# A change to a kernel

A Trainium2 kernel in Tile for eight cores. Each change is traced through the code before it is run; then its result is given, and at the end why.

## The inputs

From the reference program:

~~~python
D_MODEL = 2048
BATCH = 1
SEQ = 1024
DEPTH = 1
N_META = 16
MIX_WIDTH = D_MODEL
CONV_HEADS = 8
CONV_CH = MIX_WIDTH // 2
CONV_K = 31
POOL_WINDOWS = (2, 4, 8, 16)
POOL_GROUPS = len(POOL_WINDOWS)
POOL_CH = MIX_WIDTH - CONV_CH
POOL_GROUP_CH = POOL_CH // POOL_GROUPS
IN_COLS = 2 * CONV_CH + POOL_CH
N_EXPERT_GROUPS = 4
EXPERTS_PER_GROUP = 8
N_EXPERTS = N_EXPERT_GROUPS * EXPERTS_PER_GROUP
TOP_K = 2
EXPERT_HIDDEN = D_MODEL // 4
EXPERT_BLOCK = 128
DEEPNORM_ALPHA = (2.0 * DEPTH) ** 0.25
DEEPNORM_BETA = (8.0 * DEPTH) ** -0.25
LN_EPS = 1e-5
kernel_name = "hymba_conformer_pool_hmoe_deepnorm"
_first_inputs = setup_float32
_narrow_inputs = setup_float32
~~~

The reference program's inputs, by name, type and shape, before any split over the cores:

~~~text
x: bfloat16 [1, 1024, 2048]
meta_tokens: bfloat16 [16, 2048]
ln_in_g: bfloat16 [2048]
ln_in_b: bfloat16 [2048]
w_in: bfloat16 [1, 2048, 3072]
b_in: bfloat16 [1, 3072]
conv_w: bfloat16 [1, 31, 1, 1024]
conv_b: bfloat16 [1, 1024]
conv_ln_g: bfloat16 [1, 1024]
conv_ln_b: bfloat16 [1, 1024]
pool_w: bfloat16 [1, 4, 256, 256]
pool_b: bfloat16 [1, 4, 256]
pool_scale: bfloat16 [1, 1024]
w_out: bfloat16 [1, 2048, 2048]
b_out: bfloat16 [1, 2048]
ln_mix_g: bfloat16 [1, 2048]
ln_mix_b: bfloat16 [1, 2048]
router_group_w: bfloat16 [1, 2048, 4]
router_group_b: bfloat16 [1, 4]
router_expert_w: bfloat16 [1, 2048, 32]
router_expert_b: bfloat16 [1, 32]
w_gate: bfloat16 [1, 32, 2048, 512]
w_up: bfloat16 [1, 32, 2048, 512]
w_down: bfloat16 [1, 32, 512, 2048]
ln_ffn_g: bfloat16 [1, 2048]
ln_ffn_b: bfloat16 [1, 2048]
~~~

## The kernel

This version passes the check below. Parts that the changes do not touch are left out, as marked.

~~~python
import concourse.bass as bass
import concourse.tile as tile
from concourse import mybir
BF = mybir.dt.bfloat16
F32 = mybir.dt.float32
I32 = mybir.dt.int32
U32 = mybir.dt.uint32
ACT = mybir.ActivationFunctionType
ALU = mybir.AluOpType
GROUPS = [list(range(8))]
ALPHA = 2.0 ** 0.25
EPS = 1e-5
HALO = 30
NT = 512 + HALO
ND = 14
def input_shard_spec():
    cg = ("core_b", "hbm")
    return {
        "conv_w": (None, None, None, cg),
        "conv_b": (None, cg),
        "pool_w": (None, cg, None, None),
        "pool_b": (None, cg, None),
        "pool_scale": (None, cg),
    }
def bcast(ap, axis, n):
    v = ap.unsqueeze(axis)
    shape = list(v.shape)
    shape[axis] = n
    return v.to_broadcast(shape)
def kernel(tc, ins, outs):
    nc = tc.nc
    out = outs[0]
    pid = nc.partition_id()
    half = pid // 4
    cg = pid % 4
    dram = tc.tile_pool(name="dram", bufs=1, space=bass.MemoryType.DRAM)
    arena_p = tc.tile_pool(name="arena", bufs=1)
    keep_p = tc.tile_pool(name="keep", bufs=1)
    with dram as dr, arena_p as arena, keep_p as keep:
        K = 1024
        def at(shape, dt, name, off):
            return arena.tile(shape, dt, name=name, offset=off)
        hall = [dr.tile([1024, 1024], BF, name=f"hall{i}") for i in range(2)]
        ET = mybir.EngineType
        def after(inst, first, sync=True):
            cls = mybir.DependencyClass.Sync if sync else mybir.DependencyClass.NoSync
            tc.add_manual_dep(inst.ins, first.ins.name, mybir.DependencyInfo(cls, mybir.DependencyReason.DATA), reason="kernel order")
        xt = [at([128, 2048], BF, f"x{i}", 64 * K + 4 * K * i) for i in range(4)]
        hx = at([32, 2, 2048], BF, "hx", 132 * K)
        nc.vector.memset(hx[:, 0, :], 0.0)
        nc.scalar.dma_start(out=hx[14:30, 0, :], in_=ins["meta_tokens"][:, :])
        nc.scalar.dma_start(out=hx[0:30, 1, :], in_=ins["x"][0, 482:512, :])
        for i in range(4):
            nc.sync.dma_start(out=xt[i][:], in_=ins["x"][0, bass.ds(half * 512 + i * 128, 128), :])
        w_in = at([128, 3, 16, 256], BF, "w_in", 80 * K)
        def load_w_in():
            for j in (1, 0, 2):
                for q in range(2):
                    nc.sync.dma_start(
                        out=w_in[:, j, q * 8:(q + 1) * 8, :],
                        in_=ins["w_in"][0, q * 1024:(q + 1) * 1024, bass.ds(cg * 256 + j * 1024, 256)].rearrange("(k p) c -> p k c", p=128),
                    )
        S = {}
        def slot(i):
            S[i] = at([128, 8192], BF, f"slot{i}", 16 * i * K)
        def load(nm, e, i, dep=None):
            k = 4 if nm == "w_down" else 16
            v = S[i][:].rearrange("p (k f) -> p k f", k=k)
            hk = k // 2
            src = ins[nm][0, bass.ds(pid + 8 * e, 1)].rearrange("o (k p) f -> p (o k) f", p=128)
            for z in range(2):
                dma = nc.sync.dma_start(out=v[:, z * hk:(z + 1) * hk, :], in_=src[:, z * hk:(z + 1) * hk, :])
                if dep is not None:
                    after(dma, dep)
            return v
        def load_half(nm, e, i, z, dep):
            v = S[i][:].rearrange("p (k f) -> p k f", k=16)
            src = ins[nm][0, bass.ds(pid + 8 * e, 1)].rearrange("o (k p) f -> p (o k) f", p=128)
            dma = nc.sync.dma_start(out=v[:, z * 8:(z + 1) * 8, :], in_=src[:, z * 8:(z + 1) * 8, :])
            if dep is not None:
                after(dma, dep)
            return v
        wg, wu, wd = [None] * 4, [None] * 4, [None] * 4
        ident = keep.tile([128, 128], BF, name="ident")
        nc.gpsimd.memset(ident[:], 1.0)
        nc.gpsimd.affine_select(out=ident[:], in_=ident[:], pattern=[[1, 128]], compare_op=ALU.is_equal, fill=0.0, base=0, channel_multiplier=-1)
        identf = keep.tile([128, 128], F32, name="identf")
        nc.vector.tensor_copy(identf[:], ident[:])
        ones = keep.tile([128, 128], BF, name="ones")
        nc.vector.memset(ones[:], 1.0)
        upper = keep.tile([128, 128], BF, name="upper")
        nc.gpsimd.affine_select(out=upper[:], in_=ones[:], pattern=[[1, 128]], compare_op=ALU.is_gt, fill=0.0, base=0, channel_multiplier=-1)
        mhalf = keep.tile([128, 1], F32, name="mhalf")
        nc.vector.memset(mhalf[:], -0.5)
        it256 = keep.tile([128, 256], BF, name="it256")
        nc.gpsimd.iota(it256[:], pattern=[[1, 256]], base=0, channel_multiplier=0, allow_small_or_imprecise_dtypes=True)
        itx = keep.tile([128, 32], F32, name="itx")
        nc.gpsimd.iota(itx[:].rearrange("p (a b) -> p a b", a=8), pattern=[[1, 8], [8, 4]], base=0, channel_multiplier=0, allow_small_or_imprecise_dtypes=True)
        iR = keep.tile([128, 8], F32, name="iR")
        nc.gpsimd.iota(iR[:], pattern=[[1, 8]], base=0, channel_multiplier=0, allow_small_or_imprecise_dtypes=True)
        iP = keep.tile([128, 1], F32, name="iP")
        nc.gpsimd.iota(iP[:], pattern=[[0, 1]], base=0, channel_multiplier=1, allow_small_or_imprecise_dtypes=True)
        tab = keep.tile([128, 8], F32, name="tab")
        for g in range(4):
            nc.vector.memset(tab[:, g:g + 1], 1.0 / (2 << g))
            nc.vector.memset(tab[:, g + 4:g + 5], 1.0 / (2 << g))
        tab2 = keep.tile([128, 8], F32, name="tab2")
        nc.vector.memset(tab2[:, 0:4], 0.0)
        nc.vector.memset(tab2[:, 4:8], 1.0)
        invw = keep.tile([128, 1], F32, name="invw")
        nc.vector.tensor_copy(invw[:], tab[:, bass.ds(pid, 1)])
        mpad = keep.tile([128, 1], F32, name="mpad")
        nc.vector.tensor_copy(mpad[:], tab2[:, bass.ds(pid, 1)])
        h1 = keep.tile([128, 2048], BF, name="h1")
        own = keep.tile([128, 8], F32, name="own")
        pows = []
        def rstd_of(pool, var, n, tag):
            r = pool.tile([128, 1], F32, name="rstd" + tag)
            t = pool.tile([128, 1], F32, name="vare" + tag)
            nc.vector.tensor_scalar(out=t[:n], in0=var, scalar1=EPS, scalar2=None, op0=ALU.add)
            pows.append(nc.gpsimd.tensor_tensor(out=r[:n], in0=t[:n], in1=mhalf[:n, 0:1], op=ALU.pow))
            return r
        def ln_stats(pool, src, n, tag):
            st = pool.tile([128, 4, 6], F32, name="st" + tag)
            for c in range(4):
                nc.vector.bn_stats(out=st[:n, c, :], in_=src[:n, c * 512:(c + 1) * 512])
            mv = pool.tile([128, 2], F32, name="mv" + tag)
            nc.vector.bn_aggr(out=mv[:n], in_=st[:n])
            return mv, rstd_of(pool, mv[:n, 1:2], n, tag)
        def ln_stats_act(pool, src, junk, tag):
            s12 = pool.tile([128, 2], F32, name="s12" + tag)
            nc.scalar.activation(junk, src[:], ACT.Identity, accum_out=s12[:, 0:1])
            nc.scalar.activation(junk, src[:], ACT.Square, accum_out=s12[:, 1:2])
            mv = pool.tile([128, 2], F32, name="mv" + tag)
            nc.vector.tensor_scalar(out=mv[:], in0=s12[:], scalar1=1.0 / 2048, scalar2=None, op0=ALU.mult)
            m2 = pool.tile([128, 1], F32, name="m2" + tag)
            nc.vector.tensor_mul(m2[:], mv[:, 0:1], mv[:, 0:1])
            nc.vector.tensor_tensor(out=mv[:, 1:2], in0=mv[:, 1:2], in1=m2[:], op=ALU.subtract)
            nc.vector.tensor_scalar(out=mv[:, 1:2], in0=mv[:, 1:2], scalar1=0.0, scalar2=None, op0=ALU.max)
            return mv, rstd_of(pool, mv[:, 1:2], 128, tag)
        with tc.tile_pool(name="pa", bufs=1) as pa:
            rows = pa.tile([64, 128], BF, name="rows")
            nc.vector.memset(rows[:], 0.0)
            r0 = 0
            vec = {}
            def addrows(name, ap, n):
                nonlocal r0
                nc.sync.dma_start(out=rows[r0:r0 + n, :], in_=ap.rearrange("(n p) -> n p", p=128))
                vec[name] = r0
                r0 += n
            addrows("lig", ins["ln_in_g"][:], 16)
            addrows("lib", ins["ln_in_b"][:], 16)
            for j, nm in enumerate(("ba", "bg", "bu")):
                nc.sync.dma_start(out=rows[r0:r0 + 2, :], in_=ins["b_in"][0, bass.ds(cg * 256 + j * 1024, 256)].rearrange("(n p) -> n p", p=128))
                vec[nm] = r0
                r0 += 2
# ... lines 157 to 161 left out
            cw = pa.tile([32, 256], BF, name="cw")
            nc.sync.dma_start(out=cw[0:31, :], in_=ins["conv_w"][0, :, 0, :])
            pw = pa.tile([128, 2, 256], BF, name="pw")
            nc.sync.dma_start(out=pw[:], in_=ins["pool_w"][0, 0].rearrange("(k p) e -> p k e", p=128))
            load_w_in()
            rw = pa.tile([128, 16, 36], BF, name="rw")
            with nc.allow_non_contiguous_dma("router weights"):
                nc.sync.dma_start(out=rw[:, :, 0:4], in_=ins["router_group_w"][0].rearrange("(k p) g -> p k g", p=128))
            nc.sync.dma_start(out=rw[:, :, 4:36], in_=ins["router_expert_w"][0].rearrange("(k p) g -> p k g", p=128))
            rb = pa.tile([128, 36], BF, name="rb")
            nc.sync.dma_start(out=rb[:, 0:4], in_=ins["router_group_b"][0:1, :].to_broadcast([128, 4]))
            nc.sync.dma_start(out=rb[:, 4:36], in_=ins["router_expert_b"][0:1, :].to_broadcast([128, 32]))
            vr = keep.tile([8, 2048], BF, name="vr")
            for i, ap in enumerate((ins["ln_in_g"][:].unsqueeze(0), ins["ln_in_b"][:].unsqueeze(0), ins["b_out"][0:1, :], ins["ln_mix_g"][0:1, :],
                                    ins["ln_mix_b"][0:1, :], ins["ln_ffn_g"][0:1, :], ins["ln_ffn_b"][0:1, :])):
                nc.sync.dma_start(out=vr[i:i + 1, :], in_=ap)
            nc.sync.dma_start(out=vr[7:8, :], in_=ins["ln_ffn_b"][0:1, :])
            xo = at([128, 2048], BF, "xo", 148 * K)
            nc.sync.dma_start(out=xo[0:64, :], in_=ins["x"][0, bass.ds(pid * 64, 64), :])
            nc.sync.dma_start(out=xo[64:128, :], in_=ins["x"][0, bass.ds(pid * 64 + 512, 64), :])
            for i in range(4):
                slot(i)
            lgi = at([128, 2048], BF, "lgi", 132 * K)
            nc.sync.dma_start(out=lgi[:], in_=ins["ln_in_g"][:].unsqueeze(0).to_broadcast([128, 2048]))
            wg[0] = load("w_gate", 0, 0)
            wu[0] = load("w_up", 0, 1)
            cols = keep.tile([128, 64], F32, name="cols")
            cwT = pa.tile([128, 2, 32], BF, name="cwT")
            cwTf = pa.tile([128, 2, 32], F32, name="cwTf")
            psA = tc.tile_pool(name="psA", bufs=2, space=bass.MemoryType.PSUM)
            with psA as ps:
                hsel = at([32, 2048], BF, "hsel", 140 * K)
                junk = at([128, 2048], BF, "junk", 144 * K)
                nc.scalar.copy(hsel[:30].unsqueeze(1), hx[:30, bass.ds(half, 1), :])
                srcs = [(xt[0], 128, 0), (hsel, 30, 0), (xt[1], 128, 0), (xt[2], 128, 1), (xt[3], 128, 1)]
# ... lines 197 to 202 left out
                tp0 = ps.tile([128, 64], BF, name="tp0", tag="tp")
                nc.tensor.transpose(tp0[:], rows[:], ident[:64, :64])
                nc.vector.tensor_copy(cols[:], tp0[:])
                for ct in range(2):
                    tp1 = ps.tile([128, 32], BF, name="tp1", tag="tp")
# ... lines 208 to 210 left out
                warm = ps.tile([128, 512], F32, name="warm", tag="c")
                for i in range(24):
                    nc.tensor.matmul(warm[:], lhsT=ident[:], rhs=xt[0][:, 0:512], start=True, stop=True)
                def col(name, i=0):
                    return cols[:, vec[name] + i:vec[name] + i + 1]
                pbs = pa.tile([128, 2], F32, name="pbs")
                nc.vector.tensor_mul(pbs[:], cols[:, vec["pb"]:vec["pb"] + 2], cols[:, vec["ps"]:vec["ps"] + 2])
                hT = at([128, 16, NT], BF, "hT", 104 * K)
                NA = 286
                NH = NT // 2
                def turn_in(kts, late):
                    for kt in kts:
                        tp = ps.tile([128, NA], BF, name="tpx", tag="tp")
                        ks = slice(kt * 128, (kt + 1) * 128)
                        if late:
                            cut, base = slice(NA, NT), 0
                        else:
                            cut, base = slice(0, NA), 30
                            nc.tensor.transpose(tp[:, 0:30], hsel[:30, ks], ident[:30, :30])
                        for i in range(2):
                            nc.tensor.transpose(tp[:, base + i * 128:base + 128 + i * 128], xt[2 * late + i][:, ks], ident[:])
                        n = cut.stop - cut.start
                        if kt % 2 == 0:
                            nc.scalar.activation(hT[:, kt, cut], tp[:, :n], ACT.Identity, bias=col("lib", kt), scale=col("lig", kt))
                        else:
                            nc.vector.tensor_scalar(out=hT[:, kt, cut], in0=tp[:, :n], scalar1=col("lig", kt), scalar2=col("lib", kt), op0=ALU.mult, op1=ALU.add)
                def proj_half(p, j, ct, s):
                    for kt in range(16):
                        nc.tensor.matmul(p[:, s, :NH], lhsT=w_in[:, j, kt, ct * 128:(ct + 1) * 128],
                                         rhs=hT[:, kt, s * NH:(s + 1) * NH], start=(kt == 0), stop=(kt == 15))
                def proj(j, ct):
                    p = ps.tile([128, 2, 512], F32, name="pj", tag="big")
                    for s in range(2):
                        proj_half(p, j, ct, s)
                    return p
                turn_in(range(16), 0)
                pg0 = ps.tile([128, 2, 512], F32, name="pj", tag="big")
                proj_half(pg0, 1, 0, 0)
                turn_in(range(16), 1)
                proj_half(pg0, 1, 0, 1)
                diag = at([128, 2, 31 - ND, 128], BF, "diag", 121 * K)
                for ct in range(2):
                    dg = nc.gpsimd.tensor_tensor(
# ... lines 254 to 257 left out
                sel = pa.tile([8, 9, 128], BF, name="sel")
                self_ = keep.tile([8, 2, 128], BF, name="self_")
# ... lines 260 to 265 left out
                nc.vector.tensor_add(sel[:, 7, :], sel[:, 7, :], sel[:, 2, :])
                res = at([128, 2048], F32, "res", 152 * K)
                def residual():
                    mvo, rso = ln_stats_act(pa, xo, junk[:], "o")
                    ro = pa.tile([128, 2], F32, name="ro")
                    nc.vector.tensor_scalar(out=ro[:, 0:1], in0=rso[:], scalar1=ALPHA, scalar2=None, op0=ALU.mult)
                    nc.vector.scalar_tensor_tensor(out=ro[:, 1:2], in0=mvo[:, 0:1], scalar=-1.0, in1=ro[:, 0:1], op0=ALU.mult, op1=ALU.mult)
                    nc.scalar.activation(res[:], xo[:], ACT.Identity, bias=ro[:, 1:2], scale=ro[:, 0:1])
                    nc.gpsimd.tensor_tensor(out=res[:], in0=res[:], in1=lgi[:], op=ALU.mult)
                wo = [None] * 4
                def load_wo(q, off, dep=None, zs=(0, 1)):
                    if 0 in zs:
                        wo[q] = at([128, 4, 2048], BF, f"wo{q}", off * K)
                    for z in zs:
                        dma = nc.sync.dma_start(out=wo[q][:, 2 * z:2 * z + 2, :], in_=ins["w_out"][0, q * 512 + z * 256:q * 512 + (z + 1) * 256, :].rearrange("(k p) c -> p k c", p=128))
                        if dep is not None:
                            after(dma, dep)
                load_wo(2, 64)
                wg[1] = load("w_gate", 1, 2)
                send = pa.tile([128, 8, 4, 64], BF, name="send")
                d = pa.tile([128, 2, 512], BF, name="d")
                onesf = pa.tile([128, NT], BF, name="onesf")
# ... lines 288 to 290 left out
                for ct in range(2):
                    pg = proj(1, ct) if ct else pg0
                    sig = pa.tile([128, 2, NH], BF, name="sig")
                    nc.scalar.activation(sig[:], pg[:, :, :NH], ACT.Sigmoid, bias=col("bg", ct))
                    pv = proj(0, ct)
                    v = pa.tile([128, NT], BF, name=f"v{ct}")
                    nc.vector.scalar_tensor_tensor(out=v[:].rearrange("p (a b) -> p a b", a=2), in0=pv[:, :, :NH], scalar=col("ba", ct), in1=sig[:], op0=ALU.add, op1=ALU.mult)
                    nc.vector.tensor_scalar(out=v[:, 0:14], in0=v[:, 0:14], scalar1=mpad[:], scalar2=None, op0=ALU.mult)
                    acc = pa.tile([128, 512], F32, name=f"acc{ct}", tag=f"t2{ct}")
# ... lines 300 to 306 left out
                for ct in range(2):
                    pu = proj(2, ct)
                    u = pa.tile([128, NT], F32, name="u")
                    nc.scalar.activation(u[:].rearrange("p (a b) -> p a b", a=2), pu[:, :, :NH], ACT.Identity, bias=col("bu", ct))
                    cs = pa.tile([128, NT + 1], F32, name="cs")
                    nc.vector.memset(cs[:, 0:1], 0.0)
                    nc.vector.tensor_tensor_scan(out=cs[:, 1:NT + 1], data0=onesf[:], data1=u[:], initial=0.0, op0=ALU.mult, op1=ALU.add)
                    win = pa.tile([128, 512], F32, name="win", tag="t2a")
                    nc.gpsimd.tensor_tensor(out=win[:], in0=cs[:, 31:543], in1=cs[:, bass.ds(31 - wwin, 512)], op=ALU.subtract)
                    nc.vector.scalar_tensor_tensor(out=d[:, ct, :], in0=win[:], scalar=invw[:], in1=u[:, 30:], op0=ALU.mult, op1=ALU.subtract)
                dm = pa.tile([1, 8], F32, name="dm")
                nc.scalar.activation(dm[:, 0:1], u[0:1, 0:1], ACT.Sqrt, scale=0.0)
                for ct in range(2):
                    pc = ps.tile([128, 512], F32, name="pc", tag="c")
# ... lines 321 to 323 left out
                for et in range(2):
                    pp = ps.tile([128, 512], F32, name="pp", tag="c")
                    for ct in range(2):
                        nc.tensor.matmul(pp[:], lhsT=pw[:, ct, et * 128:(et + 1) * 128], rhs=d[:, ct, :], start=(ct == 0), stop=(ct == 1))
                    nc.scalar.activation(send[:, :, 2 + et, :], pp[:].rearrange("p (s t) -> p s t", s=8), ACT.Identity, bias=pbs[:, et:et + 1], scale=col("ps", et))
            load_wo(3, 80)
            load_wo(0, 96, zs=(0,))
            recv = pa.tile([128, 8, 4, 64], BF, name="recv")
            with tc.collective(replica_groups=GROUPS, shared_outs=[recv[:]], sems=1) as cc:
                (s0,) = cc.sems
                inc = cc.remote_dma_broadcast_einops(recv[:], send[:], remote_sem=s0, rearrange="R p S c t -> S p R c t")
                cc.wait_inc(s0, inc, acquire=[recv[:]])
            psB = tc.tile_pool(name="psB", bufs=1, space=bass.MemoryType.PSUM, reuse_waits="tile")
            with psB as ps:
                mixg = at([128, 2048], BF, "mixg", 144 * K)
                mixb = at([128, 2048], BF, "mixb", 148 * K)
                pm = [ps.tile([128, 512], F32, name=f"pm{n}") for n in range(4)]
                for n in range(4):
                    sl = slice(n * 512, (n + 1) * 512)
                    for i, dst in ((3, mixg), (4, mixb)):
                        pb_ = ps.tile([128, 512], F32, name="pbv", tag="s", bufs=2)
                        nc.tensor.matmul(pb_[:], lhsT=sel[:, i, :], rhs=vr[:, sl], start=True, stop=True)
                        nc.scalar.copy(dst[:, sl], pb_[:])
                    nc.tensor.matmul(pm[n][:], lhsT=sel[:, 7, :], rhs=vr[:, sl], start=True, stop=False)
                    nc.tensor.matmul(pm[n][:], lhsT=sel[:, 8, :], rhs=vr[:, sl], start=False, stop=False)
                sq = pa.tile([128, 8, 128], BF, name="sq", tag="t21")
                rv = recv[:].rearrange("p r c t -> p r (c t)")
                nc.vector.tensor_mul(sq[:], rv[:, :, 0:128], rv[:, :, 0:128])
                yp = pa.tile([128, 4, 2, 2, 64], BF, name="yp", tag="t2a")
# ... lines 353 to 358 left out
                pst = ps.tile([128, 2, 128], F32, name="pst", tag="s", bufs=2)
# ... lines 360 to 363 left out
                mu = pa.tile([128, 128], F32, name="mu")
                nc.vector.tensor_scalar(out=mu[:], in0=pst[:, 0, :], scalar1=1.0 / 1024, scalar2=None, op0=ALU.mult)
                musq = pa.tile([128, 128], F32, name="musq", tag="m128")
                nc.vector.tensor_mul(musq[:], mu[:], mu[:])
                var = pa.tile([128, 128], F32, name="var")
                nc.vector.scalar_tensor_tensor(out=var[:], in0=pst[:, 1, :], scalar=1.0 / 1024, in1=musq[:], op0=ALU.mult, op1=ALU.subtract)
                nc.vector.tensor_scalar(out=var[:], in0=var[:], scalar1=0.0, scalar2=EPS, op0=ALU.max, op1=ALU.add)
                rsd = pa.tile([128, 128], F32, name="rsd", tag="m128")
                nc.scalar.activation(var[:], var[:], ACT.Sqrt)
                nc.scalar.activation(dm[:, 3:4], var[0:1, 0:1], ACT.Silu, scale=0.0)
                nc.vector.reciprocal(rsd[:], var[:])
                z = at([128, 2, 4, 2, 64], F32, "z", 128 * K)
                for h in range(2):
                    m_b = bcast(bcast(mu[:, h * 64:(h + 1) * 64], 1, 2), 1, 4)
# ... lines 378 to 381 left out
                yc = pa.tile([128, 8, 2, 64], BF, name="yc", tag="t20")
                for kt in range(8):
                    nc.scalar.activation(yc[:, kt], z[:, :, kt // 2, kt % 2, :], ACT.Silu, bias=col("clb", kt), scale=col("clg", kt))
                nc.scalar.activation(dm[:, 1:2], yc[0:1, 7, 0, 0:1], ACT.Exp, scale=0.0)
                for kt in range(8, 16):
                    for n in range(4):
# ... lines 388 to 394 left out
                st = pa.tile([128, 4, 6], F32, name="stm")
                for n in range(4):
                    sl = slice(n * 512, (n + 1) * 512)
                    for kt in range(4, 8):
                        nc.tensor.matmul(pm[n][:], lhsT=yc[:, kt], rhs=wo[1][:, kt % 4, sl], start=False, stop=(kt == 7))
                    nc.vector.tensor_tensor(out=res[:, sl], in0=pm[n][:], in1=res[:, sl], op=ALU.add)
                    nc.vector.bn_stats(out=st[:, n, :], in_=res[:, sl])
                mvm = pa.tile([128, 2], F32, name="mvm")
                nc.vector.bn_aggr(out=mvm[:], in_=st[:])
                rsm = rstd_of(pa, mvm[:, 1:2], 128, "m")
                nmm = pa.tile([128, 1], F32, name="nmm")
                nc.vector.scalar_tensor_tensor(out=nmm[:], in0=mvm[:, 0:1], scalar=-1.0, in1=rsm[:], op0=ALU.mult, op1=ALU.mult)
                nc.scalar.activation(res[:, 1536:2048], res[:, 1536:2048], ACT.Identity, bias=nmm[:], scale=rsm[:])
                h1T = at([128, 16, 128], BF, "h1T", 136 * K)
                def ag_send(cc, sem, q):
                    hv = hall[q][:, :]
                    return cc.remote_dma_broadcast_einops(hv, h1[:, q * 1024:(q + 1) * 1024], remote_sem=sem, repeat="R p f -> S (R p) f")
                hvs = [hall[q][:, :] for q in range(2)]
                for q in range(2):
                    for c in range(2):
                        sl = slice(q * 1024 + c * 512, q * 1024 + (c + 1) * 512)
                        if q == 1 and c == 1:
                            nc.gpsimd.tensor_mul(res[:, sl], res[:, sl], mixg[:, sl])
                            nc.gpsimd.tensor_add(h1[:, sl], res[:, sl], mixb[:, sl])
                            continue
                        nc.vector.scalar_tensor_tensor(out=res[:, sl], in0=res[:, sl], scalar=mvm[:, 0:1], in1=mixg[:, sl], op0=ALU.subtract, op1=ALU.mult)
                        nc.vector.scalar_tensor_tensor(out=h1[:, sl], in0=res[:, sl], scalar=rsm[:], in1=mixb[:, sl], op0=ALU.mult, op1=ALU.add)
                    if q == 0:
                        with tc.collective(replica_groups=GROUPS, shared_outs=[hvs[0]], sems=1) as cc:
                            inc = ag_send(cc, cc.sems[0], 0)
                            cc.wait_inc(cc.sems[0], inc, acquire=[hvs[0]])
                    tq = ps.tile([128, 8, 128], BF, name="tq", bufs=2)
                    for k in range(8):
# ... lines 428 to 430 left out
                plg = ps.tile([128, 36], F32, name="plg", tag="s", bufs=2)
                for kt in range(16):
                    nc.tensor.matmul(plg[:], lhsT=h1T[:, kt, :], rhs=rw[:, kt, :], start=(kt == 0), stop=(kt == 15))
                lg = pa.tile([128, 40], F32, name="lg")
# ... lines 435 to 438 left out
                gm = pa.tile([128, 8], F32, name="gm")
                gi = pa.tile([128, 8], U32, name="gi")
                nc.vector.max(out=gm[:], in_=lg[:, 0:8])
                nc.vector.max_index(out=gi[:], in_max=gm[:], in_values=lg[:, 0:8])
                gif = pa.tile([128, 1], F32, name="gif")
                nc.vector.tensor_copy(gif[:], gi[:, 0:1])
                pen = pa.tile([128, 4], F32, name="pen")
                nc.vector.tensor_scalar(out=pen[:], in0=iR[:, 0:4], scalar1=gif[:], scalar2=-1e30, op0=ALU.not_equal, op1=ALU.mult)
                em = pa.tile([128, 4, 8], F32, name="em")
                nc.vector.tensor_tensor(out=em[:], in0=lg[:, 8:40].rearrange("p (a b) -> p a b", a=4), in1=bcast(pen[:], 2, 8), op=ALU.add)
                emf = em[:].rearrange("p a b -> p (a b)")
                et8 = pa.tile([128, 8], F32, name="et8")
                ei8 = pa.tile([128, 8], U32, name="ei8")
                nc.vector.max(out=et8[:], in_=emf)
                nc.vector.max_index(out=ei8[:], in_max=et8[:], in_values=emf)
                ef = pa.tile([128, 2], F32, name="ef")
                nc.vector.tensor_copy(ef[:], ei8[:, 0:2])
                ngm = pa.tile([128, 2], F32, name="ngm")
                nc.vector.tensor_scalar(out=ngm[:, 0:1], in0=gm[:, 0:1], scalar1=-1.0, scalar2=None, op0=ALU.mult)
                nc.vector.tensor_scalar(out=ngm[:, 1:2], in0=et8[:, 0:1], scalar1=-1.0, scalar2=None, op0=ALU.mult)
                eg = pa.tile([128, 4], F32, name="eg")
                gs = pa.tile([128, 1], F32, name="gs")
                nc.scalar.activation(eg[:], lg[:, 0:4], ACT.Exp, bias=ngm[:, 0:1], accum_out=gs[:])
                p2 = pa.tile([128, 1], F32, name="p2")
                nc.scalar.activation(p2[:], et8[:, 1:2], ACT.Exp, bias=ngm[:, 1:2])
                den = pa.tile([128, 1], F32, name="den")
                nc.vector.scalar_tensor_tensor(out=den[:], in0=p2[:], scalar=1.0, in1=gs[:], op0=ALU.add, op1=ALU.mult)
                g12 = pa.tile([128, 2], F32, name="g12")
                nc.vector.reciprocal(g12[:, 0:1], den[:])
                nc.vector.tensor_mul(g12[:, 1:2], g12[:, 0:1], p2[:])
                G = pa.tile([128, 32], F32, name="G")
                G2 = pa.tile([128, 32], F32, name="G2")
# ... lines 471 to 473 left out
                gsum = pa.tile([128, 8], F32, name="gsum")
                nc.vector.tensor_reduce(out=gsum[:], in_=G[:].rearrange("p (a b) -> p a b", a=8), axis=mybir.AxisListType.X, op=ALU.add)
                pgt = ps.tile([32, 128], F32, name="pgt", tag="s", bufs=2)
                nc.tensor.transpose(pgt[:], G[:], identf[:])
                GT = pa.tile([32, 128], F32, name="GT")
                nc.vector.tensor_copy(GT[:], pgt[:])
                nc.vector.tensor_scalar(out=own[:], in0=gsum[:], scalar1=0.0, scalar2=None, op0=ALU.is_gt)
                nc.scalar.activation(dm[:, 2:3], p2[0:1, :], ACT.Silu, scale=0.0)
                GrT = keep.tile([32, 128], F32, name="GrT")
                with tc.collective(replica_groups=GROUPS, shared_outs=[hvs[1], GrT[:]], sems=2) as cc:
                    s2, s1 = cc.sems
                    inc2 = cc.remote_dma_broadcast_einops(GrT[:], GT[:], remote_sem=s2, rearrange="R (S e) t -> S (R e) t", sizes={"e": 4})
                    inc1 = ag_send(cc, s1, 1)
                    cc.wait_inc(s2, inc2, acquire=[GrT[:]])
                    cc.wait_inc(s1, inc1, acquire=[hvs[1]])
        with tc.tile_pool(name="pb", bufs=1, reuse_waits="tile") as pb, tc.tile_pool(name="psC", bufs=1, space=bass.MemoryType.PSUM, reuse_waits="tile") as ps:
            for i in (6, 7, 8):
                slot(i)
            def small(shape, name, dt=F32):
                return keep.tile(shape, dt, name=name)
            pgr = ps.tile([128, 8, 4], F32, name="pgr", tag="tp", bufs=2)
# ... lines 495 to 499 left out
            ppx = ps.tile([128, 2, 8, 4], F32, name="ppx", tag="tp", bufs=2)
# ... lines 501 to 527 left out
            xT = [pb.tile([128, 16, 256], BF, name=f"xT{e}") if e < 2 else at([128, 16, 256], BF, f"xT{e}", (128 + 8 * e) * K) for e in range(4)]
            hb = pb.tile([128, 4, 4, 256], BF, name="hb")
            rf = small([1, 2, 4], "rf")
            ri = small([1, 2, 4], "ri", I32)
            def counts():
                nc.vector.tensor_scalar(out=rf[:, 0, :], in0=cnt[:], scalar1=1.0, scalar2=256.0, op0=ALU.max, op1=ALU.min)
                nc.vector.tensor_scalar(out=rf[:, 1, :], in0=cnt[:], scalar1=128.0, scalar2=511.0, op0=ALU.is_gt, op1=ALU.mult)
                nc.vector.tensor_scalar(out=rf[:, 1, :], in0=rf[:, 1, :], scalar1=1.0, scalar2=None, op0=ALU.add)
                nc.vector.tensor_copy(ri[:], rf[:])
            def index_set(tag):
                return {"g": small([128, 4, 2], "gidx" + tag, U32), "s": small([128, 4, 2], "sidx" + tag, U32), "w": small([128, 4, 2], "gate" + tag),
                        "ix": small([128, 4, 2, 5], "ix" + tag), "t": small([128, 4, 2], "tok" + tag), "i": small([128, 4, 2], "inv" + tag), "sc": ([], [])}
            def onehot(e):
                return xT[2 + e // 2][:].rearrange("p (z r) c -> p z r c", z=2)[:, e % 2]
            def index(e, p_, d_):
# ... lines 543 to 545 left out
                pix = ps.tile([128, 2, 8], F32, name="pix", tag="tp", bufs=2)
# ... lines 547 to 556 left out
            def gather(e, b, d_, xg):
                for h in range(2):
                    last = nc.gpsimd.indirect_dma_start(out=xg[:, h * 1024:(h + 1) * 1024], out_offset=None, in_=hall[h][:, :],
                                                        in_offset=bass.IndirectOffsetOnAxis(ap=d_["g"][:, e, b:b + 1], axis=0))
                return last
            def turn(e, b, xg):
                for q in range(2):
                    tq = ps.tile([128, 8, 128], BF, name="tq2", tag="tp", bufs=2)
                    for k in range(8):
                        kt = q * 8 + k
                        nc.tensor.transpose(tq[:, k, :], xg[:, kt * 128:(kt + 1) * 128], ident[:])
                    if q:
                        nc.scalar.copy(xT[e][:, q * 8:(q + 1) * 8, b * 128:(b + 1) * 128], tq[:])
                    else:
                        nc.vector.tensor_copy(xT[e][:, q * 8:(q + 1) * 8, b * 128:(b + 1) * 128], tq[:])
            def load_counts():
                sh, sh2 = [], [[], [], [], []]
                _, ns = nc.values_load_multi_w_load_instructions(ri[0:1, 0, :], engines=[ET.PE], min_val=1, max_val=256, skip_runtime_bounds_check_because="clamped to 1..256 above")
                for e in range(4):
                    r = nc.tensor.shape_register(e)
                    nc.tensor.move_shape([r], [[(1, ns[e])]])
                    sh.append(r)
                load_wide(sh2, [(ET.PE, nc.tensor)])
                return sh, sh2
            def load_wide(sh2, engs):
                _, n2s = nc.values_load_multi_w_load_instructions(ri[0:1, 1, :], engines=[t for t, _ in engs], min_val=1, max_val=512, skip_runtime_bounds_check_because="1 or 512 by construction")
                for e in range(4):
                    for _, eng in engs:
                        r = eng.shape_register(4 + e)
                        eng.move_shape([r], [[(1, n2s[e])]])
                        sh2[e].append(r)
            VA = [(ET.DVE, nc.vector), (ET.Activation, nc.scalar)]
            def gate_up(e, sh):
                for m2 in range(2):
                    pp = []
                    for wx in (wg[e], wu[e]):
                        p = ps.tile([128, 2, 256], F32, name="pgu", tag="mm", bufs=6)
# ... lines 594 to 596 left out
                                o, x = p[:, mi, :], xT[e][:, kt, :]
                                if kt:
                                    o, x = o.shape_from_register(sh[e]), x.shape_from_register(sh[e])
                                nc.tensor.matmul(o, lhsT=wx[:, kt, m * 128:(m + 1) * 128], rhs=x, start=(kt == 0), stop=(kt == 15))
                        pp.append(p)
                    sg = pb.tile([128, 2, 256], BF, name="sg", bufs=2)
                    nc.scalar.activation(sg[:], pp[0][:], ACT.Silu)
                    nc.vector.tensor_tensor(out=hb[:, e, 2 * m2:2 * m2 + 2, :], in0=pp[1][:], in1=sg[:], op=ALU.mult)
            def down(h, e, sh2, d_):
                for b in range(2):
                    yb = xT[b][:, 4 * e:4 * e + 4, :].rearrange("p a c -> p (a c)")
                    pe, dv, ac = sh2[e]
                    for n in range(2):
                        c = (2 * h + n) * 512
                        p = ps.tile([128, 512], F32, name="py", tag="mm", bufs=6)
                        for k in range(4):
                            o, x = p[:], wd[e][:, k, c:c + 512]
                            if b:
                                o, x = o.shape_from_register(pe), x.shape_from_register(pe)
                            nc.tensor.matmul(o, lhsT=hb[:, e, k, b * 128:(b + 1) * 128], rhs=x, start=(k == 0), stop=(k == 3))
                        src, dst = p[:], yb[:, n * 512:(n + 1) * 512]
                        if n:
                            if b:
                                src, dst = src.shape_from_register(ac), dst.shape_from_register(ac)
                            nc.scalar.activation(dst, src, ACT.Identity, scale=d_["w"][:, e, b:b + 1])
                        else:
                            if b:
                                src, dst = src.shape_from_register(dv), dst.shape_from_register(dv)
                            nc.vector.tensor_scalar(out=dst, in0=src, scalar1=d_["w"][:, e, b:b + 1], scalar2=None, op0=ALU.mult)
                    sc = nc.gpsimd.indirect_dma_start(out=hall[h][:, :], out_offset=bass.IndirectOffsetOnAxis(ap=d_["s"][:, e, b:b + 1], axis=0),
                                                      in_=yb, in_offset=None, bounds_check=1023, oob_is_err=False)
                    for other in d_["sc"][h]:
                        tc.declare_no_dep(sc.ins, other, reason="a token has one slot per core, so the scatters write different rows")
                    d_["sc"][h].append(sc.ins)
            def early(dep, dep2, dep3):
                load_half("w_up", 2, 5, 1, dep)
                wg[3] = load("w_gate", 3, 6, dep2)
                dep = dep3
                wu[3] = load("w_up", 3, 7, dep)
                wd[0] = load("w_down", 0, 8, dep)
            def late(e):
                if e == 0:
                    wd[1] = load("w_down", 1, 0)
                    wd[2] = load("w_down", 2, 1)
                else:
                    wd[3] = load("w_down", 3, 2)
            main = index_set("m")
            more = index_set("x")
            held = [[hb[:, 2 * b:2 * b + 2].rearrange("p a k c -> p (a k c)") for b in range(2)]]
            for e in (2, 3):
                held.append([xT[e][:].rearrange("p (z r) c -> p z (r c)", z=2)[:, b] for b in range(2)])
            held.append([pb.tile([128, 2048], BF, name=f"xg{b}")[:] for b in range(2)])
            index(0, pos, main)
            for b in range(2):
                gather(0, b, main, held[0][b])
            counts()
            nmain = load_counts()
            for e in (1, 2, 3):
                index(e, pos, main)
                if e == 1:
                    g1 = [gather(1, b, main, held[1][b]) for b in range(2)][1]
            load_wide(nmain[1], VA)
            big = nc.values_load(cmi[0:1, 0:1], min_val=0, max_val=1279, skip_runtime_bounds_check_because="a count of 1024 tokens plus 255 at most")
            with tc.If(big > 511):
                pos2 = small([128, 8, 4], "pos2")
                nc.vector.tensor_copy(pos2[:], pos[:])
                nc.vector.tensor_copy(cnt2[:], cnt[:])
                with tc.For_i(0, big // 256 - 1, 1):
                    nc.vector.tensor_scalar(out=cnt[:], in0=cnt[:], scalar1=-256.0, scalar2=None, op0=ALU.add)
                    nc.vector.tensor_scalar(out=pos2[:], in0=pos2[:], scalar1=-256.0, scalar2=None, op0=ALU.add)
                    early(None, None, None)
                    counts()
                    for e in range(4):
                        index(e, pos2, more)
                    sh, sh2 = load_counts()
                    load_wide(sh2, VA)
                    for e in range(4):
                        for b in range(2):
                            xg = hb[:, 2 * b:2 * b + 2].rearrange("p a k c -> p (a k c)")
                            gather(e, b, more, xg)
                            turn(e, b, xg)
                    for e in range(4):
                        gate_up(e, sh)
                        if e < 2:
                            late(e)
                    for h in range(2):
                        for e in range(4):
                            down(h, e, sh2, more)
                    load("w_gate", 0, 0)
                    load("w_up", 0, 1)
                    load("w_gate", 1, 2)
                    for e in range(2):
                        for b in range(2):
                            gather(e, b, main, held[e][b])
                nc.vector.tensor_copy(cnt[:], cnt2[:])
                counts()
                load_wide(load_counts()[1], VA)
            sh, sh2 = nmain
            g2, g3 = [[gather(e, b, main, held[e][b]) for b in range(2)][1] for e in (2, 3)]
            early(g1, g2, g3)
            for e in range(2):
                for b in range(2):
                    turn(e, b, held[e][b])
            for e in range(4):
                gate_up(e, sh)
                if e < 2:
                    late(e)
                    for b in range(2):
                        turn(e + 2, b, held[e + 2][b])
            ffng = at([128, 2048], BF, "ffng", 48 * K)
            ffnb = at([128, 2048], BF, "ffnb", 52 * K)
            for n in range(4):
                sl = slice(n * 512, (n + 1) * 512)
                for i, dst in ((5, ffng), (6, ffnb)):
                    pb_ = ps.tile([128, 512], F32, name="pbf", tag="tp", bufs=2)
                    nc.tensor.matmul(pb_[:], lhsT=self_[:, i - 5, :], rhs=vr[:, sl], start=True, stop=True)
                    nc.scalar.copy(dst[:, sl], pb_[:])
            pick = at([128, 8, 128], BF, "pick", 68 * K)
            for r in range(8):
                nc.vector.tensor_scalar(out=pick[:, r, :], in0=ident[:], scalar1=own[:, r:r + 1], scalar2=None, op0=ALU.mult)
            for e in range(4):
                down(0, e, sh2, main)
            with tc.tile_pool(name="pc", bufs=1, reuse_waits="tile") as pc:
                r2 = at([128, 2048], F32, "r2", 56 * K)
                stz = pc.tile([128, 4, 6], F32, name="stz")
                ys = [at([128, 8, 1024], BF, f"ys{h}", (96 + 16 * h) * K) for h in range(2)]
                with tc.collective(replica_groups=GROUPS, shared_outs=[ys[0][:], ys[1][:]], shared_ins=[hall[0][:], hall[1][:]], sems=2) as cc:
                    incs = []
                    for h in range(2):
                        if h == 1:
                            for e in range(4):
                                down(1, e, sh2, main)
                        incs.append(cc.remote_dma_broadcast_einops(ys[h][:], hall[h][:, :], remote_sem=cc.sems[h], rearrange="R (S t) d -> S t R d"))
                    for h in range(2):
                        cc.wait_inc(cc.sems[h], incs[h], acquire=[ys[h][:]])
                for h in range(2):
                    for n in range(2):
                        p = ps.tile([128, 512], F32, name="psum", tag="mm", bufs=6)
                        for r in range(8):
                            nc.tensor.matmul(p[:], lhsT=pick[:, r, :], rhs=ys[h][:, r, n * 512:(n + 1) * 512], start=(r == 0), stop=(r == 7))
                        c = 2 * h + n
                        sl = slice(c * 512, (c + 1) * 512)
                        nc.vector.scalar_tensor_tensor(out=r2[:, sl], in0=h1[:, sl], scalar=ALPHA, in1=p[:], op0=ALU.mult, op1=ALU.add)
                        nc.vector.bn_stats(out=stz[:, c, :], in_=r2[:, sl])
                mv2 = pc.tile([128, 2], F32, name="mv2")
                nc.vector.bn_aggr(out=mv2[:], in_=stz[:])
                rs2 = rstd_of(pc, mv2[:, 1:2], 128, "z")
                nmr = pc.tile([128, 1], F32, name="nmr")
                nc.vector.scalar_tensor_tensor(out=nmr[:], in0=mv2[:, 0:1], scalar=-1.0, in1=rs2[:], op0=ALU.mult, op1=ALU.mult)
                fin = at([128, 2048], BF, "fin", 64 * K)
                ev = [at([128, 8, 1024], BF, f"ev{q}", (128 + 16 * q) * K) for q in range(2)]
                for q in range(2):
                    for c in range(2):
                        sl = slice((2 * q + c) * 512, (2 * q + c + 1) * 512)
                        nc.scalar.activation(r2[:, sl], r2[:, sl], ACT.Identity, bias=nmr[:], scale=rs2[:])
                        nc.vector.tensor_mul(r2[:, sl], r2[:, sl], ffng[:, sl])
                        nc.vector.tensor_add(fin[:, sl], r2[:, sl], ffnb[:, sl])
                with tc.collective(replica_groups=GROUPS, shared_outs=[ev[0][:], ev[1][:]], sems=2) as cc:
                    for q in range(2):
                        inc = cc.remote_dma_broadcast_einops(ev[q][:], fin[:, q * 1024:(q + 1) * 1024], remote_sem=cc.sems[q], repeat="R p f -> S p R f")
                        cc.wait_inc(cc.sems[q], inc, acquire=[ev[q][:]])
                for q in range(2):
                    for h in range(2):
                        nc.sync.dma_start(out=out[0, h * 512:(h + 1) * 512, q * 1024:(q + 1) * 1024].rearrange("(r t) d -> t r d", r=8), in_=ev[q][h * 64:(h + 1) * 64, :, :])
~~~

## The check

Each version is built for the chip and then run in the instruction-level simulator with its race detector on. The run must end, and the outputs must be finite and agree with the reference within bounds. A version can fail by a data race, a semaphore race, a deadlock, NaN or inf, wrong values, a read of memory that it has not written, or a refusal by the build. The simulator fills memory that was never written with NaN and refuses most reads of bytes that still belong to an earlier tile. Tile gives a tile its slot at its first write; tiles of one tag take their slots in the order in which the code first writes them, while other ready work may be reordered; a deadlock over slots is found when the kernel is built.

## Change 1, to the kernel above

~~~diff
--- before.py
+++ after.py
@@ -1,6 +1,7 @@
 import concourse.bass as bass
 import concourse.tile as tile
 from concourse import mybir
+from concourse.libnrt import PhysicalAddress, get_dma_mask_from_physical, logical_to_physical_core_id
 BF = mybir.dt.bfloat16
 F32 = mybir.dt.float32
 I32 = mybir.dt.int32
@@ -744,17 +745,24 @@
                 nmr = pc.tile([128, 1], F32, name="nmr")
                 nc.vector.scalar_tensor_tensor(out=nmr[:], in0=mv2[:, 0:1], scalar=-1.0, in1=rs2[:], op0=ALU.mult, op1=ALU.mult)
                 fin = at([128, 2048], BF, "fin", 64 * K)
-                ev = [at([128, 8, 1024], BF, f"ev{q}", (128 + 16 * q) * K) for q in range(2)]
-                for q in range(2):
-                    for c in range(2):
-                        sl = slice((2 * q + c) * 512, (2 * q + c + 1) * 512)
-                        nc.scalar.activation(r2[:, sl], r2[:, sl], ACT.Identity, bias=nmr[:], scale=rs2[:])
-                        nc.vector.tensor_mul(r2[:, sl], r2[:, sl], ffng[:, sl])
-                        nc.vector.tensor_add(fin[:, sl], r2[:, sl], ffnb[:, sl])
-                with tc.collective(replica_groups=GROUPS, shared_outs=[ev[0][:], ev[1][:]], sems=2) as cc:
-                    for q in range(2):
-                        inc = cc.remote_dma_broadcast_einops(ev[q][:], fin[:, q * 1024:(q + 1) * 1024], remote_sem=cc.sems[q], repeat="R p f -> S p R f")
-                        cc.wait_inc(cc.sems[q], inc, acquire=[ev[q][:]])
-                for q in range(2):
+                for c in range(4):
+                    sl = slice(c * 512, (c + 1) * 512)
+                    nc.scalar.activation(r2[:, sl], r2[:, sl], ACT.Identity, bias=nmr[:], scale=rs2[:])
+                    nc.vector.tensor_mul(r2[:, sl], r2[:, sl], ffng[:, sl])
+                    nc.vector.tensor_add(fin[:, sl], r2[:, sl], ffnb[:, sl])
+                with tc.collective(replica_groups=GROUPS, shared_outs=[ys[0][:], ys[1][:]], sems=4) as cc:
+                    for arm in tc.SwitchCoreId([ET.Pool], n=256):
+                        base = arm.logical - arm.logical % 8
+                        phys = [logical_to_physical_core_id(base + r, arm.node_id_4) for r in range(8)]
+                        mask = [get_dma_mask_from_physical(p, phys[0]) for p in phys]
+                        me = arm.logical % 8
+                        to = PhysicalAddress.from_phys(phys[0], node_id=arm.node_id_4)
+                        for c in range(4):
+                            sl = slice(c * 512, (c + 1) * 512)
+                            cc.remote_dma(ys[c // 2][:, me, (c % 2) * 512:(c % 2 + 1) * 512], fin[:, sl], remote_sem=cc.sems[c], pid=to.pnc, routing_id=to.rid, dma_engine_mask=mask[me])
+                        if me == 0:
+                            for c in range(4):
+                                cc.wait_inc(cc.sems[c], sum(bin(m).count("1") for m in mask), acquire=[ys[c // 2][:, :, (c % 2) * 512:(c % 2 + 1) * 512]])
+                for c in range(4):
                     for h in range(2):
-                        nc.sync.dma_start(out=out[0, h * 512:(h + 1) * 512, q * 1024:(q + 1) * 1024].rearrange("(r t) d -> t r d", r=8), in_=ev[q][h * 64:(h + 1) * 64, :, :])
+                        nc.sync.dma_start(out=out[0, h * 512:(h + 1) * 512, c * 512:(c + 1) * 512].rearrange("(r t) d -> t r d", r=8), in_=ys[c // 2][h * 64:(h + 1) * 64, :, (c % 2) * 512:(c % 2 + 1) * 512])
~~~

### Trace

1. The diff in order. Hunk 1 imports `PhysicalAddress`, `get_dma_mask_from_physical` and `logical_to_physical_core_id`. Hunk 2 removes the tiles `ev[0]`, `ev[1]` (arena 128K to 160K) and the two-level q, c loop, which becomes `for c in range(4)` over `r2` and `fin`. The collective's `shared_outs` become `ys[0][:]` and `ys[1][:]` (arena 96K to 128K), and `sems` goes from 2 to 4. The broadcasts become one `cc.remote_dma` per 512-column chunk inside `tc.SwitchCoreId([ET.Pool], n=256)`. The waits stand under `if me == 0:`. The output DMAs become eight, reading `ys` instead of `ev`.

2. The normalising loop. Old slices were `(2 * q + c) * 512`, giving 0, 512, 1024, 1536. New slices are `c * 512`, giving the same four. The three instructions per chunk keep their engines and operands: ScalarE writes fp32 `r2`, VectorE multiplies by `ffng` and adds `ffnb` into bf16 `fin`. The columns of `fin` are all written before the sends read them. Nothing changes in value here.

3. Space. No tile is added and 32 KiB per partition of `ev` go away. `ys[h]` is [128, 8, 1024] bf16, 16 KiB, at 96K and 112K. Does any later tile sit over it? `r2` is at 56K to 64K, `fin` at 64K to 68K, `pick` at 68K to 70K. None touches 96K to 128K, so the reused bytes still belong to `ys`.

4. Reuse of `ys` as a destination. Its previous contents are rows of `hall`, read by `nc.tensor.matmul(p[:], lhsT=pick[:, r, :], rhs=ys[h][:, r, n * 512:(n + 1) * 512], ...)`. Could a peer's chunk land on core 0 before core 0's matmuls have read them? On one core `fin` depends on `mv2`, hence on all four `stz` parts, hence on all of that core's matmuls; that orders only the sender's own reads. For core 0's reads the protection is the collective's `shared_outs=[ys[0][:], ys[1][:]]`, under which peers await a ready signal; the same tiles served as `shared_outs` in the collective before. The bytes are declared, so no unordered write is visible in the printed lines. How the ready signals behave when the sends sit in switch arms is not printed.

5. Shapes and rows. For c=0, me=0 the destination is `ys[0][:, 0, 0:512]`, [128, 512], source `fin[:, 0:512]`. For c=1, me=3 it is `ys[0][:, 3, 512:1024]` from `fin[:, 512:1024]`. For c=3, me=7 it is `ys[1][:, 7, 512:1024]` from `fin[:, 1536:2048]`. The eight senders write disjoint middle indices. The old placement was `"R p f -> S p R f"`, partition p, index R, so the layout matches. On the output, c=3, h=1 writes rows 512 to 1023, columns 1536 to 2047, from `ys[1][64:128, :, 512:1024]`. Row h*512 + r*64 + t agrees with the token order of `xo`: `pid * 64` for the lower half and `pid * 64 + 512` for the upper.

6. Semaphore counts on core 0. Chunk c has its own `cc.sems[c]`, so a later chunk cannot fill an earlier chunk's count. The Trainium skill's DMA page warns about exactly such sharing between transfers in flight. Here each semaphore is shared by eight senders, but the wait asks for `sum(bin(m).count("1") for m in mask)`, the total over all eight, so no subset meets it if each engine of a mask posts one. The skill describes one strongly ordered +1 per participating engine for ordinary DMAs; it does not say what `remote_dma` with a mask posts. If the posted count were 16 per sender the wait could pass early; no printed line shows that. The masks are computed with the same function on both ends, `mask[me]` for the send and all of `mask` for the wait, so the two sides agree by construction.

7. Control flow. `arm.logical - arm.logical % 8` gives base 0 for logical 0 to 7, 8 for 8 to 15, and up to 248 for 255. For logical 5, `me` is 5 and `to` names `phys[0]`. For logical 0 it names itself, so core 0's own chunk also passes through `remote_dma` and is counted. Sends precede waits in the arm for `me == 0`, and other arms have no waits, so core 0 does not block its own contribution and no cycle of waits appears.

8. Who receives. The removed call `repeat="R p f -> S p R f"` delivered every sender R to every receiver S. In the new loop every arm uses the same `to = PhysicalAddress.from_phys(phys[0], ...)`. Across the eight arms 8 × 4 = 32 chunks are sent, all to the first core. Cores 1 to 7 receive none. What do they then hold in `ys`? The previous collective wrote `ys[h][:]` through `"R (S t) d -> S t R d"`: rows of `hall` for the core's own 128 tokens from each of eight cores, before `pick` selects and adds them. That is written memory of the same tile, so neither NaN fill nor a stale-tile refusal applies.

9. What those cores do next. The final `nc.sync.dma_start(out=out[0, ...], in_=ys[c // 2][...])` lies outside the switch and outside `if me == 0:`. It is issued on all eight cores. On core 0 it follows `acquire=[ys[c // 2][:, :, ...]]`, so it copies the assembled result. On core 5, for c=0, h=0, it writes rows 0 to 511, columns 0 to 511 of that core's `out` with the old contents of `ys[0]`. `h1` times `ALPHA`, the layer norm, `ffng` and `ffnb` are all absent there. Nothing races, because no peer writes core 5's `ys` in this collective.

10. Does anything later repair those outputs? The eight output DMAs are the last printed lines. `input_shard_spec` shards some inputs only; no printed line says that the output is taken from the first core alone. The earlier version carefully gave all eight cores the whole result. If the comparison covers every core's `out`, seven of eight are finite and wrong. If it takes one copy from the first core, steps 5 and 6 make that copy right.

11. Remaining places. Four semaphores are few beside the 256 on the core, of which some are reserved. Each out DMA still has 64 partitions on its SBUF side and reads whole 1 KiB runs. `fin` is not overwritten after its sends. `gate_up` and `index`, partly left out, are not touched.

12. Weighing. No space fault, operand fault or missing local wait was found. Open risks are the posted count of a masked `remote_dma` and the acquisition inside switch arms. The strongest finding, present on every schedule, is that cores 1 to 7 copy the old contents of `ys` to `out`. Whether it is met depends on which copies are compared, which the printed lines leave open. The forecast is wrong values, held with moderate confidence, with a pass the main alternative.

Verdict before the run: it gives wrong values (chance of passing: 45 in 100).

### Result

The version passed the check.

## Why change 1 passed

A near version read memory that it had not written, or went out of bounds:

~~~text
concourse.bass_interp.WorkerFailure: Worker process crashed during simulation: 2 (exit code 1), 4 (exit code 1), 5 (exit code 1), 6 (exit code 1), 7 (exit code 1), 8 (exit code 1)
Worker 2 raised RuntimeError: Attempt to read data for sbuf tensor ev_3871 (id: 201) accessed memory that's potentially conflicting with
- slot8_1122 (line 43, id: 139)
- xT2_1161 (line 43, id: 153)
- xT3_1162 (line 43, 
~~~

From that version to this one:

~~~diff
--- before.py
+++ after.py
@@ -746,5 +746,4 @@
                 nc.vector.scalar_tensor_tensor(out=nmr[:], in0=mv2[:, 0:1], scalar=-1.0, in1=rs2[:], op0=ALU.mult, op1=ALU.mult)
                 fin = at([128, 2048], BF, "fin", 64 * K)
-                ev = at([128, 8, 2048], BF, "ev", 128 * K)
                 for c in range(4):
                     sl = slice(c * 512, (c + 1) * 512)
@@ -752,5 +751,5 @@
                     nc.vector.tensor_mul(r2[:, sl], r2[:, sl], ffng[:, sl])
                     nc.vector.tensor_add(fin[:, sl], r2[:, sl], ffnb[:, sl])
-                with tc.collective(replica_groups=GROUPS, shared_outs=[ev[:]], sems=4) as cc:
+                with tc.collective(replica_groups=GROUPS, shared_outs=[ys[0][:], ys[1][:]], sems=4) as cc:
                     for arm in tc.SwitchCoreId([ET.Pool], n=256):
                         base = arm.logical - arm.logical % 8
@@ -761,9 +760,9 @@
                         for c in range(4):
                             sl = slice(c * 512, (c + 1) * 512)
-                            cc.remote_dma(ev[:, me, sl], fin[:, sl], remote_sem=cc.sems[c], pid=to.pnc, routing_id=to.rid, dma_engine_mask=mask[me])
+                            cc.remote_dma(ys[c // 2][:, me, (c % 2) * 512:(c % 2 + 1) * 512], fin[:, sl], remote_sem=cc.sems[c], pid=to.pnc, routing_id=to.rid, dma_engine_mask=mask[me])
                         if me == 0:
                             for c in range(4):
-                                cc.wait_inc(cc.sems[c], sum(bin(m).count("1") for m in mask), acquire=[ev[:, :, c * 512:(c + 1) * 512]])
+                                cc.wait_inc(cc.sems[c], sum(bin(m).count("1") for m in mask), acquire=[ys[c // 2][:, :, (c % 2) * 512:(c % 2 + 1) * 512]])
                 for c in range(4):
                     for h in range(2):
-                        nc.sync.dma_start(out=out[0, h * 512:(h + 1) * 512, c * 512:(c + 1) * 512].rearrange("(r t) d -> t r d", r=8), in_=ev[h * 64:(h + 1) * 64, :, c * 512:(c + 1) * 512])
+                        nc.sync.dma_start(out=out[0, h * 512:(h + 1) * 512, c * 512:(c + 1) * 512].rearrange("(r t) d -> t r d", r=8), in_=ys[c // 2][h * 64:(h + 1) * 64, :, (c % 2) * 512:(c % 2 + 1) * 512])
~~~

The riskiest access is the final `nc.sync.dma_start(out=out[0, ...], in_=ys[c // 2][...])`, which every core issues although all arms send to `phys[0]`. On the first core, `acquire=[ys[c // 2][:, :, ...]]` makes those reads wait for the count. The wait is only a declaration, and the join pads the other arms to the same total, so no core hangs on data it never gets.

On cores 1 to 7 the read is legal because the earlier collective, `"R (S t) d -> S t R d"`, had already filled both `ys` tiles on every core. They copy the old contents of `ys`; the pass implies that those copies are not compared with the reference.

The near version made `ev = at([128, 8, 2048], BF, "ev", 128 * K)` the destination. Only the first core received it. Its 128K to 160K covers `slot8` (128K), `xT2` (144K) and `xT3` (152K), the tiles the message names when it refuses a read of `ev_3871`. The rule, from the message and the stated check, is that most reads of bytes still belonging to an earlier tile are refused. Changing the destination to `ys` removes that read. The message lists six crashed workers; why one possible receiver-less core is absent is not shown.

On a chip. No chip run of this version is shown, and a pass in the simulator leaves that open.

The trace in hindsight. Steps 8 and 9 traced the stale copies correctly and saw that they were written bytes of the same tile. Step 12 left open which copies are compared, yet forecast wrong values by leaning towards all eight cores' `out` being compared. Step 10 had named the other case. No printed line states which copies are compared, but the changed code speaks for the first core: `to = PhysicalAddress.from_phys(phys[0], ...)` and `if me == 0:` deliberately assemble the result there alone. That was evidence to weigh, not proof.

Step 7 credits the order of sends before waits for the absence of a cycle. The real reason is that `cc.wait_inc` by default executes nothing and holds no engine. It also left out the join, after which every core's output DMAs depend on the largest announced total; the padding of the other arms is what lets cores 1 to 7 go on.

The two open risks that step 12 lists, the posted count of step 6 and the acquisition inside switch arms, did not show as failures in this pass.

To carry over. When an all-core exchange is narrowed to one receiver while every core still copies the destination out, check that the destination already holds written bytes of its own tile on the cores that receive nothing, and ask which core's output is compared.
